# A change to a kernel

A Trainium2 kernel in raw Bass. Each change is traced through the code before it is run; then its result is given, and at the end why.

## The inputs

From the reference program:

~~~python
D_MODEL = 1024
BATCH = 1
SEQ = 256
DEPTH = 2
CHUNK = 64
N_A_LAYERS = DEPTH // 2
N_B_LAYERS = DEPTH - N_A_LAYERS
SSM_EXPAND = 2
D_INNER = SSM_EXPAND * D_MODEL
SSM_HEAD_DIM = 64
SSM_HEADS = D_INNER // SSM_HEAD_DIM
SSM_GROUPS = 8
SSM_HEADS_PER_GROUP = SSM_HEADS // SSM_GROUPS
D_STATE = 128
D_CONV = 4
CONV_DIM = D_INNER + 2 * SSM_GROUPS * D_STATE
D_IN_PROJ = 2 * D_INNER + 2 * SSM_GROUPS * D_STATE + SSM_HEADS
DT_MIN = 1e-3
DT_MAX = 1e-1
SB_HEADS = 16
SB_HEAD_DIM = D_MODEL // SB_HEADS
SB_WIDTH = SB_HEADS * SB_HEAD_DIM
Q_BLOCK = 128
D_FF = 4 * D_MODEL
DEEPNORM_ALPHA = (2 * DEPTH) ** 0.25
DEEPNORM_BETA = (8 * DEPTH) ** -0.25
LN_EPS = 1e-5
RMS_EPS = 1e-5
DEPTH_2 = 1
H_A = 8
HD_A = 64
W_A = H_A * HD_A
MOBA_BLOCK = 256
MOBA_TOPK = 3
Q_CHUNK = 64
NUM_BUCKETS = 32
MAX_EXACT = NUM_BUCKETS // 2
MAX_DISTANCE = 128
H_B = 4
HD_B = 128
W_B = H_B * HD_B
CONV_K = 4
DN_CHUNK = 64
N_GROUPS = 4
EXPERTS_PER_GROUP = 8
TOPK_IN_GROUP = 2
D_FF_EXPERT = 256
def setup_inputs(seed=0):
    out = dict(first_inputs(seed))
    for name, value in second_inputs(seed + 1).items():
        if name != "x":
            out[name + "_2"] = value
    return out
def setup_inputs(seed=0):
    import zlib
    import numpy as np
    out = dict(_drawn_inputs(seed))
    spreads = {}
    factors = {'ssm_conv_b': 3.473,
     'rel_bias_2': 3.225,
     'final_norm_w_2': 7.716,
     'norm1_w_2': 8.0,
     'norm2_w_2': 5.204,
     'b_mod_2': 3.135,
     'onorm_w_2': 8.0,
     'b_rg_2': 8.0,
     'b_re_2': 45.626}
    for name, (base, spread) in spreads.items():
        noise = np.random.default_rng([zlib.crc32(name.encode()), seed]).standard_normal(out[name].shape)
        drawn = base * np.exp(spread * noise) if base else spread * noise
        out[name] = jnp.asarray(drawn.astype(out[name].dtype))
    for name, factor in factors.items():
        out[name] = (out[name] * factor).astype(out[name].dtype)
    return out
~~~

## The kernel

This version passes the check below. Parts that the changes do not touch are left out, as marked.

~~~python
from contextlib import ExitStack
import concourse.bass as bass
from concourse import mybir
F32 = mybir.dt.float32
F32R = mybir.dt.float32r
ACT = mybir.ActivationFunctionType
ALU = mybir.AluOpType
AX_X = mybir.AxisListType.X
P = 128
T = 256
TT = T // P
D = 1024
KD = D // P
# ... lines 14 to 24 left out
EXPERTS = 32
# ... lines 26 to 28 left out
RING = 6
# ... lines 30 to 39 left out
CONST = {}
# ... lines 41 to 58 left out
ROWS_W = _n
# ... lines 60 to 67 stand in the diff
    return 24 * g + (half if n == 0 else 3 * n - 1 + half)
def down_index(e):
    g, n = divmod(e, 8)
# ... lines 71 to 93 left out
def gate_up_at(e, half):
    return at("moe", gate_up_index(e, half))
def down_at(e):
    return at("moe", down_index(e))
RAW_FROM = gate_up_at(0, 1) + 1
# ... lines 99 to 111 left out
    return at(("k", "q")[i % 2], i // 2)
# ... lines 113 to 120 stand in the diff
HALF_DONE = {(0, 0): 1, (1, 0): 2, (1, 1): 3, (2, 0): 4, (3, 0): 5, (3, 1): 6}
DT_AFTER = 9
def unit_half(t, c):
    return t[:, :].rearrange("p (k f) -> p k f", k=KD)[:, :, c * P:(c + 1) * P]
def wait(eng, sem, value):
    if isinstance(value, int) and value <= 0:
        return
    eng.wait_ge(sem, value)
# ... lines 129 to 135 left out
def build(nc, x, weights, small, consts, levels, onehot, cols, rows, ln_rows, rms_rows, b_mod, rel_bias, out):
    with ExitStack() as ctx:
        def mem(name, kib, shape, dt=F32):
            return nc.alloc_sbuf_tensor_at(name, shape, dt, offset=16512 + int(kib * 1024))
# ... lines 140 to 142 left out
        PS = ctx.enter_context(nc.psum_tensor("banks", [P, 8, 512], F32))
# ... lines 144 to 156 left out
        ident = const[:, slice(*CONST["ident"])]
        anti = const[:, slice(*CONST["anti"])]
        triu_ones = const[:, slice(*CONST["triu_ones"])]
        triu, ones = triu_ones[:, 0:128], triu_ones[:, 128:256]
        mask_neg = const[:, slice(*CONST["mask_neg"])]
        later = const[:, slice(*CONST["later"])]
        before = const[:, slice(*CONST["before"])]
# ... lines 164 to 170 left out
        ms8, rs8 = tiny[:, 42:50], tiny[:, 50:58]
# ... lines 172 to 183 left out
        X = mem("X", 184, [P, TT, D_INNER])
# ... lines 185 to 199 left out
        pre = mem("pre_norm", 176, [P, TT, D])
# ... lines 201 to 256 left out
        mm_a = mem("mix", 176, [P, TT, D])
        bg_rows = mem("beta_rows", 194, [8, T])
        lg = mem("logits", 176, [P, TT, 36])
# ... lines 260 to 284 stand in the diff
        gbuf = [mem(f"gate_silu{b}", 188 + 2 * b, [P, 512]) for b in range(2)]
# ... lines 286 to 294 left out
        S = Signals()
# ... lines 296 to 301 left out
        def bank(n, m=1):
# ... lines 303 to 335 left out
        def _(act):
# ... lines 337 to 460 left out
            def rows_high(m, t):
                act.wait_ge(S["rows_tr"], 2 * m + t + 1)
                for e in range(2):
                    last = A(aTh[e][:, :, t * P:(t + 1) * P], tr_bank(0, 2 + t)[:, 2 * e:2 * e + 2, :], ACT.Copy)
                last.then_inc(S["act_hi"], 1)
# ... lines 466 to 516 left out
            def kq_read(i, bank):
                act.wait_ge(S["unit_done"], kq_at(i) + 1)
                dst, scale = ((kT, 1.0), (qT, 0.125))[i % 2]
# ... lines 520 to 642 left out
            def s_exp(n):
                act.wait_ge(S["att_top"], SB_PAIRS + n + 1)
                wait(act, S["att_second"], SB_PAIRS + n - 1)
                for c, (b, e) in enumerate(((0, P), (P, 384))):
                    A(prob[n % 2][:, b:e], zbuf[n % 2][:, b:e][:, ::-1], ACT.Exp, bias=nmx[:, 2 * n + c:2 * n + c + 1],
                      accum_out=sums[:, 2 * n + c:2 * n + c + 1]).then_inc(S["att_weight"], 1)
# ... lines 649 to 706 left out
            for t in range(TT):
                act.wait_ge(S["delta_tr"], 7 + t + 1)
                A(ybTh[:, :, t * P:(t + 1) * P], tr_bank(0, 4 + t), ACT.Copy).then_inc(S["yb_hi"], 1)
            def normed_high(t):
                A(hnh[:, t, :], hn[:, t, :], ACT.Copy).then_inc(S["hn_hi"], 1)
# ... lines 712 to 732 left out
            for t in range(TT):
                A(route[:, 1, t, 0:4], lg[:, t, 0:4], ACT.Exp, bias=rsc[:, 2 + t:3 + t], accum_out=rsc[:, 4 + t:5 + t]
# ... lines 735 to 759 stand in the diff
                            last = A(eT[:, :, 64 * n:64 * n + 64], PS[:, 1, 128 * n:128 * n + 128].rearrange(
                                "p (c s) -> p c s", c=2), ACT.Copy)
                    else:
                        last = A(eT[:, :, :], PS[:, 1, 0:T].rearrange("p (c s) -> p c s", c=2), ACT.Copy)
# ... lines 764 to 774 stand in the diff
                    act.wait_ge(*unit_ready(v))
# ... lines 776 to 782 stand in the diff
                            split_m(gate_up_at(e, half))
                        act.wait_ge(S["unit_done"], gate_up_at(e, 1) + 1)
# ... lines 785 to 787 left out
                    A(eTh[e % 2][:, :, :], PS[:, 2, :].rearrange("p (c t) -> p c t", c=2), ACT.Copy
                      ).then_inc(S["act_hi"], 1)
                    if e % 2:
                        split_m(down_at(e - 1))
# ... lines 792 to 798 stand in the diff
                every()
# ... lines 800 to 806 stand in the diff
                act.wait_ge(S["ms_sum"], TT + t + 1)
                rms_root(t, 2 * t)
        @block.tensor
        def _(pe):
            mm = pe.matmul
            def product(out, a, b, start, stop):
                mm(out, a[0], b[0], start=start, stop=False)
                mm(out, a[0], b[1], start=False, stop=False)
                return mm(out, a[1], b[0], start=False, stop=stop)
            def split_unit(u, ks):
                pe.wait_ge(S["w_lo_done"], u + 1)
                v = u - RAW_FROM
                parts = (hi[u % RING], lo[u % RING]) if v < 0 else (hi_m[v % 2], lo_m[v % RAW_RING])
                return [t[:, :].rearrange("p (k f) -> p k f", k=ks) for t in parts]
# ... lines 821 to 877 left out
            hT = tiles(hTh, hTl)
# ... lines 879 to 998 left out
            out_tile(1, 1).then_inc(S["unit_done"], 1)
            out_tile(5, 0)
            group_sums(GROUPS - 1)
            out_tile(5, 1).then_inc(S["unit_done"], 1)
# ... lines 1003 to 1005 left out
            out_tile(7, 0).then_inc(S["tile_done"], 1)
            out_tile(3, 1).then_inc(S["unit_done"], 1)
            out_tile(7, 1, lambda last: to_T_half(0, 0, h, 0, 0)).then_inc(S["unit_done"], 1)
# ... lines 1009 to 1044 left out
                up_tile(1, 0, lambda: to_T_half(1, 0, h, 4 * r - 4, 0)).then_inc(S["rows_done"], 1)
                to_T_half(1, 1, h, 4 * r - 4, 0)
                up_tile(0, 1).then_inc(S["unit_done"], 1)
# ... lines 1048 to 1060 left out
                down_tile(CHUNKS - 1, 0, half_signal).then_inc(S["tile_done"], 1)
                down_tile(CHUNKS - 2, 1).then_inc(S["unit_done"], 1)
                down_tile(CHUNKS - 1, 1, last_middle).then_inc(S["unit_done"], 1)
# ... lines 1064 to 1080 left out
                v_tile(n, 1).then_inc(S["unit_done"], 1)
# ... lines 1082 to 1086 left out
            def sb_scores(p):
# ... lines 1088 to 1094 left out
                for c in range(2):
                    own = PS[:, 2 * (p % 2) + c, :].rearrange("p (n k) -> p n k", k=P)[:, 0:3:2, :]
# ... lines 1097 to 1122 left out
            v_tile(2, 1).then_inc(S["unit_done"], 1)
            sb_scores(1)
            v_tile(3, 0)
            v_tile(3, 1).then_inc(S["unit_done"], 1)
# ... lines 1127 to 1141 left out
                    o_tile(0, 1).then_inc(S["unit_done"], 1)
# ... lines 1143 to 1149 left out
            o_tile(2, 1).then_inc(S["unit_done"], 1)
            sb_values(SB_PAIRS - 1)
            o_tile(1, 0).then_inc(S["half_done"], 1)
            o_tile(3, 0).then_inc(S["tile_done"], 1)
            o_tile(1, 1).then_inc(S["unit_done"], 1)
            o_tile(3, 1, lambda last: to_T_half(0, 0, h, 8, 0)).then_inc(S["unit_done"], 1)
# ... lines 1156 to 1179 left out
                va_zb_tile(n, 1).then_inc(S["unit_done"], 1)
            va_zb_tile(3, 0)
            va_zb_tile(3, 1).then_inc(S["unit_done"], 1)
# ... lines 1183 to 1353 left out
            up_b_tile(1, 0).then_inc(S["tile_done"], 1)
            up_b_tile(0, 1).then_inc(S["unit_done"], 1)
            to_T_tile(5, 0, mm_a, 20, 0)
            up_b_tile(1, 1).then_inc(S["unit_done"], 1)
# ... lines 1358 to 1365 left out
            wout2_tile(3, 0).then_inc(S["tile_done"], 1)
            for n in range(2):
                wout2_tile(n, 1).then_inc(S["unit_done"], 1)
            to_T_tile(6, 0, hn, 24, 0)
            for n in range(2, 4):
                wout2_tile(n, 1).then_inc(S["unit_done"], 1)
            def logits(t):
                pe.wait_ge(S["tr_lo"], 24 + 2 * t + 2)
                return small_tile(PS[:, 0, 64 * t:64 * t + 36], t, 40, 36)
# ... lines 1375 to 1388 stand in the diff
                for k in range(KD):
                    x = [f(k)[:, 0:P] for f in hT]
                    product(PS[:, 0, 0:36], x, [s[:, k, 40:76] for s in (wsh, wsl)], k == 0, k == KD - 1)
                    if k < 4:
                        product(PS[:, DENSE[0], :], x, [s[:, k, :] for s in w], k == 0, False)
            logits_and_dense()
            to_T_tile(6, 1, hn, 24, 0)
# ... lines 1396 to 1413 stand in the diff
                    return raw_m[v % RAW_RING][:, :].rearrange("p (k f) -> p k f", k=ks)
                def gate_up(p):
                    g, j = divmod(p, 4)
                    x = hgT[g % 2]
                    for half in range(2):
                        if p == 0:
                            w = raw_unit(half, 4).rearrange("p k (i h f) -> p k h i f", i=2, h=2)
                            own = [(64, [w[:, k, h, :, :] for k in range(4)]) for h in range(2)]
                        else:
                            own = [(128 * j + 64 * n, [raw_unit(6 * p - 2 + 2 * n + half, 4)[:, k, :] for k in range(4)])
                                   for n in range(2)]
                        for k in range(4):
                            kk = 4 * half + k
                            if p == 0:
                                pe.wait_ge(*((S["ch_dve"], kk // 2 + 1) if kk % 2 else (S["ch_act"], kk // 2 + 1)))
                            for n, (c, w) in enumerate(own):
                                o = PS[64 * n:64 * n + 64, 0, 0:256 if p == 0 else 512]
                                last = mm(o, x[:, kk, c:c + 64], w[k], start=kk == 0, stop=kk == 7)
# ... lines 1432 to 1442 stand in the diff
                        pe.wait_ge(S["gu_done"], 2)
# ... lines 1444 to 1450 stand in the diff
                        last = pe.transpose(PS[:, 1, o:o + P], ge[:, c * P:(c + 1) * P], ident)
                    last.then_inc(S["e_tr"], 1)
# ... lines 1453 to 1461 stand in the diff
                            for n in range(2):
                                o = PS[64 * n:64 * n + 64, DOWN_BANKS[c], :]
                                last = mm(o, eT[:, k, 64 * n:64 * n + 64], w[n][:, k, 512 * c:512 * c + 512],
# ... lines 1465 to 1484 stand in the diff
                    if j == 0 and g:
                        pe.wait_ge(S["ch_act"], 4 * g + 4)
                        pe.wait_ge(S["ch_dve"], 4 * g + 4)
# ... lines 1488 to 1504 stand in the diff
                    pe.wait_ge(S["gu_done"], gated_by(e))
                    if e:
                        pe.wait_ge(S["act_lo"], 32 + e)
# ... lines 1508 to 1512 left out
                def down(e):
                    pe.wait_ge(S["act_lo"], 32 + e + 1)
                    unit_N(down_at(e), tiles(eTh[e % 2], eTl[e % 2]), 0, 2, outs, e == 0, e == EXPERTS - 1)
                pe.wait_ge(S["mod_read"], 12)
                for e in range(EXPERTS):
# ... lines 1518 to 1523 left out
                    if e % 2:
# ... lines 1525 to 1531 stand in the diff
                every()
        @block.vector
        def _(dve):
            tt, ts, stt = dve.tensor_tensor, dve.tensor_scalar, dve.scalar_tensor_tensor
# ... lines 1536 to 1542 left out
            def tr_low(r, n, bank):
                dve.wait_ge(S["tr_hi"], 4 * r + n + 1)
                a = (slice(None), slice(4 * (n % 2), 4 * (n % 2) + 4), slice(n // 2 * P, (n // 2 + 1) * P))
                tt(hTl[a], tr_bank(n, bank), hTh[a].bitcast(F32), ALU.subtract).then_inc(S["tr_lo"], 1)
# ... lines 1547 to 1552 left out
            def softplus(out, n, s, before=0):
                dve.wait_ge(s, before + 1)
# ... lines 1555 to 1559 left out
                dve.wait_ge(s, before + 2)
# ... lines 1561 to 1663 left out
            def halves():
                return [(c, slice(512 * c, 512 * c + 512)) for c in range(2)]
            def ln_part(r, t, c, last_unit, banks):
                if c == 1:
                    dve.wait_ge(*(S["tile_done"], r + 1) if t == 0 else (S["unit_done"], last_unit))
# ... lines 1669 to 1709 left out
            def rows_low(m, t):
                dve.wait_ge(S["act_hi"], CHUNKS * m + t + 1)
                for e in range(2):
                    c = slice(t * P, (t + 1) * P)
                    last = tt(aTl[e][:, :, c], tr_bank(0, 2 + t)[:, 2 * e:2 * e + 2, :], aTh[e][:, :, c].bitcast(F32),
                              ALU.subtract)
                last.then_inc(S["act_lo"], 1)
# ... lines 1717 to 1969 left out
            for m in range(1, 7):
                for t in range(TT):
                    dve.wait_ge(S["v_mm"], 2 * m + t - 1)
                    b = slice(4 * t, 4 * t + 4)
                    x, bank = (Xi, 2 + t) if m < 6 else (XiT, 4 + t)
# ... lines 1975 to 2011 left out
                dve.wait_ge(*(S["tile_done"], 5) if t == 0 else (S["unit_done"], at("wout2")))
# ... lines 2013 to 2024 left out
                dve.wait_ge(*(S["tile_done"], 6) if t == 0 else (S["unit_done"], at("moe")))
# ... lines 2026 to 2051 left out
            dve.wait_ge(S["small_mm"], 5 + 1)
            tt(lg[:, :, :], PS[:, 0, 0:128].rearrange("p (t n) -> p t n", t=TT)[:, :, 0:36],
               rr["b_route"].rearrange("p (o n) -> p o n", o=1).to_broadcast([P, TT, 36]), ALU.add
               ).then_inc(S["small_read"], 1)
            dve.wait_ge(S["small_read"], 5 + 1)
            step(dve.reduce_max(rsc[:, 0:2], lg[:, :, 0:4], axis=AX_X))
            ts(rsc[:, 2:4], rsc[:, 0:2], -1.0, None, ALU.mult).then_inc(S["rt_max"], 1)
            oh_g, leg, oh1, oh2 = route[:, 0, :, 0:4], route[:, 2, :, :], route[:, 3, :, :], route[:, 4, :, :]
            first_best(oh_g, lg[:, :, 0:4], rsc[:, 0:2], rsc[:, 6:8], 4)
            for t in range(TT):
                g4 = oh_g[:, t, :].rearrange("p (g o) -> p g o", o=1).to_broadcast([P, 4, 8])
# ... lines 2063 to 2070 left out
            tt(rsc[:, 10:12], rsc[:, 10:12], rsc[:, 8:10], ALU.subtract).then_inc(S["rt_max"], 1)
            step(tt(leg, oh1, oh2, ALU.add))
# ... lines 2073 to 2105 stand in the diff
            step(dve.reciprocal(rsc[:, 12:14], rsc[:, 12:14]))
# ... lines 2107 to 2109 left out
            step(tt(oh1, oh1, oh2, ALU.add))
            for t in range(TT):
# ... lines 2112 to 2144 stand in the diff
                            ).then_inc(S["yg_sb"], 1)
# ... lines 2146 to 2155 stand in the diff
                    dve.wait_ge(S["w_hi_done"], u + 1)
                    tt(lo_m[v % RAW_RING][:, :], raw_m[v % RAW_RING][:, :], hi_m[v % 2][:, :].bitcast(F32), ALU.subtract
                       ).then_inc(S["w_lo_done"], 1)
                for e in range(EXPERTS):
# ... lines 2160 to 2167 left out
                    dve.wait_ge(S["act_hi"], 32 + e + 1)
                    tt(eTl[e % 2][:, :, :], PS[:, 2, :].rearrange("p (c t) -> p c t", c=2), eTh[e % 2][:, :, :].bitcast(F32),
                       ALU.subtract).then_inc(S["act_lo"], 1)
# ... lines 2171 to 2174 left out
                for t in range(TT):
                    for c, s in halves():
# ... lines 2177 to 2185 stand in the diff
                every()
# ... lines 2187 to 2197 left out
        def _(pool):
# ... lines 2199 to 2205 left out
            pool.memset(mhalf, -0.5).then_inc(S["pool_init"], 1)
            pool.wait_ge(S["pool_init"], 1)
# ... lines 2208 to 2250 left out
            pool.dma_start(rms_row[1][:, :], rms_rows[:, D:2 * D].to_broadcast([P, D])).then_inc(S["rms_rows_in"], 16)
# ... lines 2252 to 2263 left out
            for t in range(TT):
                pool.wait_ge(S["kk_read"], t + 1)
                a = Ub[:, 4 * t:4 * t + 4, :]
                pool.tensor_tensor(a, a, wide(before), ALU.mult).then_inc(S["kk_masked"], 1)
# ... lines 2268 to 2278 left out
            pool.tensor_tensor(rs8, rs8, mhalf, ALU.pow).then_inc(S["o_rstd"], 1)
# ... lines 2280 to 2286 stand in the diff
def _tiles(w, k):
# ... lines 2288 to 2380 left out
~~~

## The check

Each version is built for the chip and then run in the instruction-level simulator with its race detector on. The run must end, and the outputs must be finite and agree with the reference within bounds. A version can fail by a data race, a semaphore race, a deadlock, NaN or inf, wrong values, a read of memory that it has not written, or a refusal by the build. The simulator fills memory that was never written with NaN and refuses most reads of bytes that still belong to an earlier tile. The race detector takes semaphore waits and drains, with what follows from them, as order. Queue order serves between TensorE's matmuls and transposes, except in the row-tile case below; on another engine it does not order a compute instruction's write after an earlier compute instruction's read, whatever the distance. It also counts as data races, when nothing orders them, two engines on one PSUM bank and 32-partition quadrant, reads included; two matmuls from different row tiles of one tiling mode into one bank and quadrant; and two Pool instructions in which different Q7 cores both read or both write the same 16 partitions, the cores being counted from each operand's start partition. A wait on an engine's compute instruction covers its earlier compute instructions. Most reads of SBUF or PSUM bytes last written under another tensor's name are refused, padding included.

## Change 1, to the kernel above

~~~diff
--- before.py
+++ after.py
@@ -60,8 +60,8 @@
 SMALL_W = 76
 TABLE_W = 384
 SLOTS = 64
-CROWD = SLOTS
-RAW_RING = 12
+CROWD = 2 * SLOTS
+RAW_RING = 11
 EXPERT_PAIRS = 16
 def gate_up_index(e, half):
     g, n = divmod(e, 8)
@@ -113,8 +113,9 @@
 O_BANKS = ((5, 1), (0, 3))
 DENSE = (4, 3)
 DOWN_BANKS = (2, 7)
-FIRST_CHUNK_BANKS = (2, 7, 5, 6)
-OUT_Y = ((3, 4), (5, 6))
+FIRST_CHUNK_BANKS = (2, 7, 6)
+GROUP_Y = (3, 4)
+ROW_BANKS = (5, 6)
 OUT_BANKS = ((1, 7), (2, 3))
 X_BANKS = (4, 0, 2, 3)
 L2_ORDER = (1, 2, 3, 0)
@@ -260,25 +261,33 @@
         route = mem("route_tmp", 176.5, [P, 5, TT, 8])
         rsc = tiny[:, 128:144]
         le = mem("route_le", 177.75, [P, TT, 32])
-        comb = mem("combine", 178, [P, TT, 32])
+        place_comb = mem("place_combine", 181, [P, 2, TT, EXPERTS])
+        place, comb = place_comb[:, 0, :, :], place_comb[:, 1, :, :]
         hnh = mem("normed_hi", 160, [P, TT, D], F32R)
         hnl = mem("normed_lo", 168, [P, TT, D], F32R)
-        picked = mem("picked", 178.25, [P, TT, EXPERTS])
-        place = mem("places", 178.5, [P, TT, EXPERTS])
-        slots = mem("slot_numbers", 181, [P, SLOTS])
+        picked = mem("picked", 178.25, [P, TT, EXPERTS + 4])
+        group_place = mem("group_places", 178.75, [P, TT, 4])
+        slots = mem("slot_numbers", 183.5, [P, P])
         slot_w = mem("slot_weights", 182, [P, EXPERT_PAIRS])
-        top = mem("fullest", 182.25, [P, 1])
+        top = mem("fullest", 182.25, [P, 2])
         most = mem("most", 182.5, [P, 1], mybir.dt.int32)
-        unread_sum = mem("unread_sum", 183, [P, T])
-        choose = [mem(f"choose{b}", 128 + 4 * b, [P, TT, 8, SLOTS], F32R) for b in range(2)]
-        weigh = mem("weigh", 203, [P, TT, 8, SLOTS])
+        unread_sum = mem("unread_sum", 183, [P, P])
+        row_pc = mem("row_place_combine", 182.75, [P, 16])
+        own = mem("group_rows", 202, [P, TT, P], F32R)
+        ownT = [mem(f"group_rows_T{b}", 179 + b, [P, T], F32R) for b in range(2)]
+        rows_hi, rows_lo = mem("row_values_hi", 128, [P, D], F32R), mem("row_values_lo", 132, [P, D], F32R)
+        choose0 = mem("choose_first", 205, [P, TT, SLOTS])
+        choose = mem("choose", 205.5, [P, 8, SLOTS], F32R)
+        weigh = mem("weigh", 203, [P, 8, SLOTS])
+        yg_at = 16 * ((RAW_FROM + 5) % RING) + 8
+        gyh, gyl = mem("group_y_hi", yg_at, [P, D], F32R), mem("group_y_lo", yg_at + 4, [P, D], F32R)
         hgT = [mem("group_T0", 104, [P, KD, 8 * SLOTS]), mem("group_T1", 136, [P, KD, 8 * SLOTS])]
         ysum = mem("pair_y", 152, [P, D])
         yh, yl = mem("pair_y_hi", 184, [P, D], F32R), mem("pair_y_lo", 188, [P, D], F32R)
         sg = mem("pair_silu", 194, [P, 256])
         ge = mem("pair_gated", 195, [P, 256])
         eT = mem("pair_gated_T", 200, [P, 2, P])
-        spread = [mem(f"spread{b}", 201 + b, [P, T], F32R) for b in range(2)]
+        spread = [mem(f"spread{b}", 201 + b / 2, [P, P], F32R) for b in range(2)]
         raw_m = [mem(f"raw_m{i}", raw_slot_kib(i), [P, UNIT]) for i in range(RAW_RING)]
         lo_m = [mem(f"w_lo_m{i}", raw_slot_kib(i), [P, UNIT], F32R) for i in range(RAW_RING)]
         hi_m = [mem(f"w_hi_m{b}", 160 + 8 * b, [P, UNIT], F32R) for b in range(2)]
@@ -735,25 +744,47 @@
                   ).then_inc(S["small_act"], 1)
             act.wait_ge(S["rt_max"], 2)
             A(rsc[:, 10:12], rsc[:, 10:12], ACT.Exp).then_inc(S["small_act"], 1)
+            def rows_high(g):
+                for c in range(2):
+                    act.wait_ge(S["rows_done"], 2 + 2 * g + c + 1)
+                    A(rows_hi[:, 512 * c:512 * c + 512], PS[:, ROW_BANKS[c], :], ACT.Copy).then_inc(S["hn_hi"], 1)
+            rows_high(0)
             act.wait_ge(S["unit_done"], gate_up_at(0, 1) + 1)
             for t in range(TT):
                 A(gbuf[0][:, 256 * t:256 * t + 256], PS[:, DENSE[t], 0:256], ACT.Silu).then_inc(S["g_silu"], 1)
             def chunk(g, n, bank):
                 act.wait_ge(S["ch_mm"], 8 * g + n + 1)
                 A(hgT[g % 2][:, n, :], PS[:, bank, :], ACT.Copy).then_inc(S["ch_act"], 1)
+            def own_T(g):
+                act.wait_ge(S["rows_tr"], 4 + g + 1)
+                A(ownT[g % 2][:, :], PS[:, ROW_BANKS[0], 0:T], ACT.Copy).then_inc(S["small_act"], 1)
+            def group_high(g):
+                for c in range(2):
+                    act.wait_ge(S["sc_mm"], 8 * g + 6 + c + 1)
+                    A(gyh[:, 512 * c:512 * c + 512], PS[:, GROUP_Y[c], :], ACT.Copy).then_inc(S["act_hi"], 1)
             def sparse():
                 for n in range(0, KD, 2):
-                    chunk(0, n, FIRST_CHUNK_BANKS[n % 4])
+                    chunk(0, n, FIRST_CHUNK_BANKS[n % 3])
+                    if n == 0:
+                        own_T(0)
                 for p in range(EXPERT_PAIRS):
                     g, j = divmod(p, 4)
                     w = 128 if p == 0 else 256
                     act.wait_ge(S["unit_done"], RAW_FROM + (2 if p == 0 else 6 * p + 2))
                     A(sg[:, 0:w], PS[:, 0, 0:w], ACT.Silu).then_inc(S["g_silu"], 1)
                     act.wait_ge(S["st_mm"], p + 1)
-                    A(unread_sum[:, :], PS[:, 1, T:2 * T], ACT.Copy, accum_out=slot_w[:, p:p + 1]
+                    A(unread_sum[:, :], PS[:, 1, T:T + P], ACT.Copy, accum_out=slot_w[:, p:p + 1]
                       ).then_inc(S["pair_act"], 1)
                     if g < 3:
-                        chunk(g + 1, 2 * j, DOWN_BANKS[0])
+                        if j == 0:
+                            rows_high(g + 1)
+                        elif j == 1:
+                            chunk(g + 1, 0, DOWN_BANKS[0])
+                        elif j == 2:
+                            chunk(g + 1, 2, DOWN_BANKS[0])
+                            chunk(g + 1, 4, ROW_BANKS[0])
+                        else:
+                            chunk(g + 1, 6, DOWN_BANKS[0])
                     act.wait_ge(S["e_tr"], p + 1)
                     if p == 0:
                         for n in range(2):
@@ -764,11 +795,17 @@
                     last.then_inc(S["pair_act"], 1)
                     if p == EXPERT_PAIRS - 1:
                         act.preload_act_table_set("natural_log_exp_and_others")
+                    if g < 3 and j == 3:
+                        own_T(g + 1)
+                    if g and j == 0:
+                        group_high(g - 1)
                     for c in range(2):
                         s = slice(512 * c, 512 * c + 512)
                         act.wait_ge(S["yg_sb"], 2 * p + c + 1)
-                        wait(act, S["sc_mm"], p)
+                        if p:
+                            act.wait_ge(S["sc_mm"], 2 * p - 1 + c)
                         A(yh[:, s], ysum[:, s], ACT.Copy).then_inc(S["yg_hi"], 1)
+                group_high(3)
             def every():
                 def split_m(u):
                     v = u - RAW_FROM
@@ -776,7 +813,7 @@
                     act.wait_ge(S["unit_done"], u - 1)
                     A(hi_m[v % 2][:, :], raw_m[v % RAW_RING][:, :], ACT.Copy).then_inc(S["w_hi_done"], 1)
                 act.wait_ge(S["rt_done"], 2)
-                act.wait_ge(S["ch_mm"], 4)
+                act.wait_ge(S["rows_done"], 4)
                 for e in range(EXPERTS):
                     if e:
                         for half in range(2):
@@ -792,7 +829,7 @@
                         split_m(down_at(e))
                 act.preload_act_table_set("natural_log_exp_and_others")
             act.wait_ge(S["small_read"], 6 + 1)
-            crowd = act.value_load(most[0:1, 0:1], min_val=0, max_val=T)
+            crowd = act.value_load(most[0:1, 0:1], min_val=0, max_val=2 * T)
             with act.If(crowd <= CROWD):
                 sparse()
             with act.Else():
@@ -800,7 +837,7 @@
             for c in range(2):
                 for t in range(TT):
                     s = slice(512 * c, 512 * c + 512)
-                    act.wait_ge(S["moe_done"], 2 * c + t + 1)
+                    act.wait_ge(S["moe_done"], 12 + 2 * c + t + 1)
                     A(pre[:, t, s], h[:, t, s], ACT.Square, accum_out=ms8[:, 2 * t + c:2 * t + c + 1]
                       ).then_inc(S["rms_sq"], 1)
             for t in range(TT):
@@ -1375,14 +1412,14 @@
             def dense(half, t, middle=None):
                 return tile_N(gate_up_at(0, half), t, hT, 4 * half, 4, [[PS[:, b, :] for b in DENSE]], half == 0,
                               half == 1, middle)
-            def ranks(last):
+            def ranks():
                 pe.wait_ge(S["rt_done"], 1)
                 m = [picked[:, t, :] for t in range(TT)]
-                mm(PS[:, 2, 0:32], before, m[0], start=True, stop=True)
-                mm(PS[:, 2, 32:64], ones, m[0], start=True, stop=False)
-                mm(PS[:, 2, 32:64], before, m[1], start=False, stop=True)
-                mm(PS[:, 2, 64:96], ones, m[0], start=True, stop=False)
-                mm(PS[:, 2, 64:96], ones, m[1], start=False, stop=True).then_inc(S["small_mm"], 1)
+                mm(PS[:, 2, 0:36], before, m[0], start=True, stop=True)
+                mm(PS[:, 2, 36:72], ones, m[0], start=True, stop=False)
+                mm(PS[:, 2, 36:72], before, m[1], start=False, stop=True)
+                mm(PS[:, 2, 72:108], ones, m[0], start=True, stop=False)
+                mm(PS[:, 2, 72:108], ones, m[1], start=False, stop=True).then_inc(S["small_mm"], 1)
             def logits_and_dense():
                 pe.wait_ge(S["tr_lo"], 24 + 2)
                 w = split_unit(gate_up_at(0, 0), 4)
@@ -1396,18 +1433,45 @@
             dense(1, 0)
             logits(1).then_inc(S["small_mm"], 1)
             dense(0, 1).then_inc(S["unit_done"], 1)
-            dense(1, 1, ranks).then_inc(S["unit_done"], 1)
+            def group_rows(g):
+                pe.wait_ge(S["select"], 3 * g + 1)
+                if g:
+                    for t in range(TT):
+                        last = mm(PS[:, 1, 384:400], own[:, t, :].bitcast(F32), place_comb[:, :, t, 8 * g:8 * g + 8],
+                                  start=t == 0, stop=t == 1)
+                    last.then_inc(S["small_mm"], 1)
+                else:
+                    pe.wait_ge(S["rt_done"], 2)
+                    first_rows(0)
+                for c in range(2):
+                    for t in range(TT):
+                        for i, part in enumerate((hnh, hnl)):
+                            last = mm(PS[:, ROW_BANKS[c], :], own[:, t, :], part[:, t, 512 * c:512 * c + 512],
+                                      start=t == 0 and i == 0, stop=t == 1 and i == 1)
+                    last.then_inc(S["rows_done"], 1)
+            def first_rows(n):
+                for t in range(TT):
+                    last = mm(PS[:, 1, 384 + 8 * n:392 + 8 * n], own[:, t, :].bitcast(F32), place_comb[:, n, t, 0:8],
+                              start=t == 0, stop=t == 1)
+                last.then_inc(S["small_mm"], 1)
+            def rows_T(g):
+                for t in range(TT):
+                    last = pe.transpose(PS[:, ROW_BANKS[0], t * P:(t + 1) * P], own[:, t, :].bitcast(F32), ident)
+                last.then_inc(S["rows_tr"], 1)
             def chunk(g, n, bank):
-                for t in range(TT):
-                    for i, part in enumerate((hnh, hnl)):
-                        last = mm(PS[:, bank, :], part[:, t, n * P:(n + 1) * P],
-                                  choose[g % 2][:, t, :, :].rearrange("p e s -> p (e s)"),
-                                  start=t == 0 and i == 0, stop=t == 1 and i == 1)
+                for i, part in enumerate((rows_hi, rows_lo)):
+                    last = mm(PS[:, bank, :], part[:, n * P:(n + 1) * P], choose[:, :, :].rearrange("p e s -> p (e s)"),
+                              start=i == 0, stop=i == 1)
                 last.then_inc(S["ch_mm"], 1)
-            pe.wait_ge(S["hn_lo"], 2)
-            pe.wait_ge(S["select"], 1)
-            for n in range(4):
-                chunk(0, n, FIRST_CHUNK_BANKS[n])
+            w = split_unit(gate_up_at(0, 1), 4)
+            for k in range(4):
+                if k == 1:
+                    ranks()
+                if k == 3:
+                    pe.wait_ge(S["hn_lo"], 2)
+                    group_rows(0)
+                last = product(PS[:, DENSE[1], :], [f(4 + k)[:, P:T] for f in hT], [s[:, k, :] for s in w], False, k == 3)
+            last.then_inc(S["unit_done"], 1)
             def sparse():
                 def raw_unit(v, ks):
                     pe.wait_ge(*unit_ready(v))
@@ -1432,11 +1496,9 @@
                         last.then_inc(S["unit_done"], 3 if p and half else 1)
                 def spread_T(p):
                     g, j = divmod(p, 4)
-                    pe.wait_ge(S["select"], 2 * g + 2)
-                    for t in range(TT):
-                        last = pe.transpose(PS[:, 1, T + t * P:T + (t + 1) * P],
-                                            weigh[:, t, 2 * j:2 * j + 2, :].rearrange("p e s -> p (e s)"), ident)
-                    last.then_inc(S["st_mm"], 1)
+                    pe.wait_ge(S["select"], 3 * g + 3)
+                    pe.transpose(PS[:, 1, T:T + P], weigh[:, 2 * j:2 * j + 2, :].rearrange("p e s -> p (e s)"), ident
+                                 ).then_inc(S["st_mm"], 1)
                 def gated_T(p):
                     pe.wait_ge(S["s_ready"], p + 1)
                     if p == 0:
@@ -1444,7 +1506,7 @@
                         for c in range(2):
                             for t in range(TT):
                                 mm(PS[:, 1, 64 * c:64 * c + 64], ubuf[0][:, 256 * t + c * P:256 * t + (c + 1) * P],
-                                   choose[0][:, t, 0, :].bitcast(F32), start=t == 0, stop=t == 1)
+                                   choose0[:, t, :], start=t == 0, stop=t == 1)
                     pe.wait_ge(S["gu_done"], 2 + p + 1)
                     for c in range(1 if p == 0 else 2):
                         o = P if p == 0 else c * P
@@ -1453,9 +1515,10 @@
                 def down(p):
                     pe.wait_ge(S["pair_act"], 2 * p + 2)
                     wait(pe, S["yg_sb"], 2 * p)
-                    if p < 12:
-                        pe.wait_ge(S["ch_act"], 4 + p + 1)
-                        pe.wait_ge(S["ch_dve"], 4 + p + 1)
+                    g, j = divmod(p, 4)
+                    if g < 3 and j:
+                        pe.wait_ge(S["ch_act"], 4 * g + 4 + (1, 2, 4)[j - 1])
+                        pe.wait_ge(S["ch_dve"], 4 * g + 4 + (1, 2, 4)[j - 1])
                     w = [raw_unit(6 * p + 2 + n, 2) for n in range(2)]
                     for c in range(2):
                         for k in range(2):
@@ -1465,20 +1528,35 @@
                                           start=k == 0, stop=k == 1)
                         last.then_inc(*((S["half_down"], 1) if c == 0 else (S["unit_done"], 2)))
                 def scattered(p):
+                    g, j = divmod(p, 4)
+                    if g and j == 0:
+                        pe.wait_ge(S["act_lo"], 32 + 2 * g)
                     for c in range(2):
                         pe.wait_ge(S["yg_lo"], 2 * p + c + 1)
-                        for t in range(TT):
-                            for i, part in enumerate((yh, yl)):
-                                last = mm(PS[:, OUT_Y[t][c], :], spread[p % 2][:, t * P:(t + 1) * P],
-                                          part[:, 512 * c:512 * c + 512], start=p == 0 and i == 0,
-                                          stop=p == EXPERT_PAIRS - 1 and i == 1)
-                            if p == EXPERT_PAIRS - 1:
-                                last.then_inc(S["sc_mm"], 1)
-                    if p < EXPERT_PAIRS - 1:
+                        for i, part in enumerate((yh, yl)):
+                            last = mm(PS[:, GROUP_Y[c], :], spread[p % 2][:, :], part[:, 512 * c:512 * c + 512],
+                                      start=j == 0 and i == 0, stop=j == 3 and i == 1)
                         last.then_inc(S["sc_mm"], 1)
-                for n in range(4, KD):
-                    pe.wait_ge(*((S["ch_dve"], n // 2 - 1) if n % 2 else (S["ch_act"], n // 2 - 1)))
-                    chunk(0, n, FIRST_CHUNK_BANKS[n % 4])
+                def to_tokens(g, c, banks):
+                    pe.wait_ge(S["act_lo"], 32 + 2 * g + c + 1)
+                    for t in range(TT):
+                        for i, part in enumerate((gyh, gyl)):
+                            last = mm(PS[:, banks[t], :], ownT[g % 2][:, t * P:(t + 1) * P],
+                                      part[:, 512 * c:512 * c + 512], start=i == 0, stop=i == 1)
+                        last.then_inc(S["tile_done"], 1)
+                def row_chunks(g, first, banks):
+                    pe.wait_ge(S["select"], 3 * g + 2)
+                    for n in range(2):
+                        chunk(g, first + n, banks[n])
+                pe.wait_ge(S["select"], 2)
+                pe.wait_ge(S["hn_lo"], 2 + 2)
+                for n in range(KD):
+                    if n >= 3:
+                        pe.wait_ge(S[("ch_act", "ch_dve")[(n - 3) % 2]], (n - 3) // 2 + 1)
+                    chunk(0, n, FIRST_CHUNK_BANKS[n % 3])
+                    if n == 1:
+                        rows_T(0)
+                first_rows(1)
                 pe.wait_ge(S["mod_read"], 12)
                 for p in range(EXPERT_PAIRS):
                     g, j = divmod(p, 4)
@@ -1488,17 +1566,37 @@
                     gate_up(p)
                     spread_T(p)
                     if g < 3:
-                        wait(pe, S["yg_sb"], 2 * p)
-                        pe.wait_ge(S["select"], 2 * g + 3)
-                        for n in range(2):
-                            chunk(g + 1, 2 * j + n, DOWN_BANKS[n])
-                    if g == 3:
+                        if j == 0:
+                            pe.wait_ge(S["small_act"], 8 + g + 1)
+                            group_rows(g + 1)
+                        else:
+                            wait(pe, S["yg_sb"], 2 * p)
+                            if j == 1:
+                                pe.wait_ge(S["hn_lo"], 2 + 2 * (g + 1) + 2)
+                            row_chunks(g + 1, (0, 2, 6)[j - 1], DOWN_BANKS)
+                        if j == 2:
+                            wait(pe, S["moe_done"], 4 * g)
+                            row_chunks(g + 1, 4, ROW_BANKS)
+                        if j == 3:
+                            pe.wait_ge(S["ch_act"], 4 * (g + 1) + 3)
+                            rows_T(g + 1)
+                    if g and j == 1:
+                        to_tokens(g - 1, 0, ROW_BANKS)
+                    early = g == 3 and j != 1
+                    if early:
                         scattered(p - 1)
                     gated_T(p)
-                    if 0 < p < 12:
+                    if p and not early:
                         scattered(p - 1)
+                    if g and j == 1:
+                        pe.wait_ge(S["moe_done"], 4 * (g - 1) + 2)
+                        to_tokens(g - 1, 1, ROW_BANKS)
                     down(p)
                 scattered(EXPERT_PAIRS - 1)
+                pe.wait_ge(S["moe_done"], 12)
+                to_tokens(3, 0, ROW_BANKS)
+                pe.wait_ge(S["yg_sb"], 2 * EXPERT_PAIRS)
+                to_tokens(3, 1, DOWN_BANKS)
             def every():
                 outs = [[PS[:, 3 + 2 * c + t, :] for t in range(TT)] for c in range(2)]
                 def transposes(e):
@@ -1525,7 +1623,7 @@
                         down(e - 1)
                         down(e)
             pe.wait_ge(S["small_read"], 6 + 1)
-            crowd = pe.value_load(most[0:1, 0:1], min_val=0, max_val=T)
+            crowd = pe.value_load(most[0:1, 0:1], min_val=0, max_val=2 * T)
             with pe.If(crowd <= CROWD):
                 sparse()
             with pe.Else():
@@ -2073,33 +2171,39 @@
             def spread_over(dst, t, e8):
                 g4 = oh_g[:, t, :].rearrange("p (g o) -> p g o", o=1).to_broadcast([P, 4, 8])
                 e4 = e8[:, t, :].rearrange("p (o e) -> p o e", o=1).to_broadcast([P, 4, 8])
-                return tt(dst[:, t, :].rearrange("p (g e) -> p g e", g=4), g4, e4, ALU.mult)
+                return tt(dst[:, t, 0:EXPERTS].rearrange("p (g e) -> p g e", g=4), g4, e4, ALU.mult)
+            dve.tensor_copy(picked[:, :, EXPERTS:EXPERTS + 4], oh_g)
             for t in range(TT):
                 last = spread_over(picked, t, leg)
             last.then_inc(S["rt_done"], 1)
             normed_low(1)
             dve.wait_ge(S["small_mm"], 6 + 1)
             dve.wait_ge(S["rt_done"], 1)
-            step(stt(place[:, :, :].rearrange("p t e -> p (t e)"), picked[:, :, :].rearrange("p t e -> p (t e)"), -1000.0,
-                     PS[:, 2, 0:64], ALU.mult, ALU.add))
-            step(dve.reduce_max(top[:, :], PS[:, 2, 64:96], axis=AX_X))
-            dve.tensor_copy(most[:, :], top[:, :]).then_inc(S["small_read"], 1)
-            def choose_slots(g):
+            ranked = PS[:, 2, 0:72].rearrange("p (t e) -> p t e", t=TT)
+            step(stt(group_place[:, :, :], picked[:, :, EXPERTS:EXPERTS + 4], -1000.0, ranked[:, :, EXPERTS:EXPERTS + 4],
+                     ALU.mult, ALU.add))
+            dve.wait_ge(S["pool_init"], 3 + 1)
+            def own_rows(g):
                 for t in range(TT):
-                    last = tt(choose[g % 2][:, t, :, :],
-                              slots[:, :].rearrange("p (o s) -> p o s", o=1).to_broadcast([P, 8, SLOTS]),
-                              place[:, t, 8 * g:8 * g + 8].rearrange("p (e o) -> p e o", o=1).to_broadcast([P, 8, SLOTS]),
-                              ALU.is_equal)
+                    last = ts(own[:, t, :], slots[:, :], group_place[:, t, g:g + 1], None, ALU.is_equal)
                 last.then_inc(S["select"], 1)
+            own_rows(0)
+            step(stt(place[:, :, :], picked[:, :, 0:EXPERTS], -1000.0, ranked[:, :, 0:EXPERTS], ALU.mult, ALU.add))
+            step(dve.reduce_max(top[:, 0:1], PS[:, 2, 72:104], axis=AX_X))
+            step(dve.reduce_max(top[:, 1:2], PS[:, 2, 104:108], axis=AX_X))
+            step(stt(top[:, 0:1], top[:, 0:1], 2.0, top[:, 1:2], ALU.mult, ALU.max))
+            dve.tensor_copy(most[:, :], top[:, 0:1]).then_inc(S["small_read"], 1)
+            for t in range(TT):
+                ts(choose0[:, t, :], slots[:, 0:SLOTS], place[:, t, 0:1], None, ALU.is_equal)
+            def choose_slots():
+                tt(choose[:, :, :], slots[:, 0:SLOTS].rearrange("p (o s) -> p o s", o=1).to_broadcast([P, 8, SLOTS]),
+                   row_pc[:, 0:8].rearrange("p (e o) -> p e o", o=1).to_broadcast([P, 8, SLOTS]), ALU.is_equal
+                   ).then_inc(S["select"], 1)
             def weigh_slots(g):
-                dve.wait_ge(S["select"], 2 * g + 1)
-                for t in range(TT):
-                    last = tt(weigh[:, t, :, :], choose[g % 2][:, t, :, :].bitcast(F32),
-                              comb[:, t, 8 * g:8 * g + 8].rearrange("p (e o) -> p e o", o=1).to_broadcast([P, 8, SLOTS]),
-                              ALU.mult)
-                last.then_inc(S["select"], 1)
-            dve.wait_ge(S["pool_init"], 3 + 1)
-            choose_slots(0)
+                dve.wait_ge(S["select"], 3 * g + 2)
+                tt(weigh[:, :, :], choose[:, :, :].bitcast(F32),
+                   row_pc[:, 8:16].rearrange("p (e o) -> p e o", o=1).to_broadcast([P, 8, SLOTS]), ALU.mult
+                   ).then_inc(S["select"], 1)
             dve.wait_ge(S["small_act"], 5 + 3)
             step(ts(rsc[:, 12:14], rsc[:, 10:12], 1.0, None, ALU.add))
             step(tt(rsc[:, 12:14], rsc[:, 12:14], rsc[:, 4:6], ALU.mult))
@@ -2112,33 +2216,69 @@
                 last = spread_over(comb, t, oh1)
             last.then_inc(S["rt_done"], 1)
             dve.wait_ge(S["rt_done"], 2)
+            def rows_low(g):
+                for c, s in halves():
+                    dve.wait_ge(S["hn_hi"], 2 + 2 * g + c + 1)
+                    tt(rows_lo[:, s], PS[:, ROW_BANKS[c], :], rows_hi[:, s].bitcast(F32), ALU.subtract
+                       ).then_inc(S["hn_lo"], 1)
             def chunk(g, n, bank):
                 dve.wait_ge(S["ch_mm"], 8 * g + n + 1)
                 dve.tensor_copy(hgT[g % 2][:, n, :], PS[:, bank, :]).then_inc(S["ch_dve"], 1)
+            def group_low(g):
+                for c, s in halves():
+                    dve.wait_ge(S["act_hi"], 32 + 2 * g + c + 1)
+                    tt(gyl[:, s], PS[:, GROUP_Y[c], :], gyh[:, s].bitcast(F32), ALU.subtract).then_inc(S["act_lo"], 1)
+            def add_rows(g, c, banks):
+                s = slice(512 * c, 512 * c + 512)
+                for t in range(TT):
+                    dve.wait_ge(S["tile_done"], 6 + 4 * g + 2 * c + t + 1)
+                    if g:
+                        dve.wait_ge(S["moe_done"], 4 * (g - 1) + 2 * c + t + 1)
+                    tt(h[:, t, s], h[:, t, s], PS[:, banks[t], :], ALU.add).then_inc(S["moe_done"], 1)
             def sparse():
+                dve.wait_ge(S["small_mm"], 7 + 1)
+                step(dve.tensor_copy(row_pc[:, 0:8], PS[:, 1, 384:392]))
+                choose_slots()
+                rows_low(0)
                 for n in range(1, KD, 2):
-                    chunk(0, n, FIRST_CHUNK_BANKS[n % 4])
+                    chunk(0, n, FIRST_CHUNK_BANKS[n % 3])
                     if n == 3:
                         for t in range(TT):
                             dve.wait_ge(S["g_silu"], t + 1)
                             s = slice(256 * t, 256 * t + 256)
                             tt(ubuf[0][:, s], PS[:, DENSE[t], 256:512], gbuf[0][:, s], ALU.mult).then_inc(S["gu_done"], 1)
+                dve.wait_ge(S["small_mm"], 8 + 1)
+                step(dve.tensor_copy(row_pc[:, 8:16], PS[:, 1, 392:400]))
                 weigh_slots(0)
-                choose_slots(1)
+                dve.wait_ge(S["rows_tr"], 4 + 1)
+                own_rows(1)
                 for p in range(EXPERT_PAIRS):
                     g, j = divmod(p, 4)
                     w = 128 if p == 0 else 256
                     dve.wait_ge(S["g_silu"], 2 + p + 1)
                     tt(ge[:, 0:w], PS[:, 0, w:2 * w], sg[:, 0:w], ALU.mult).then_inc(S["gu_done"], 1)
                     dve.wait_ge(S["pair_act"], 2 * p + 1)
-                    wait(dve, S["sc_mm"], p - 1)
-                    ts(spread[p % 2][:, :], PS[:, 1, T:2 * T], 0.0, None, ALU.is_gt).then_inc(S["s_ready"], 1)
+                    wait(dve, S["sc_mm"], 2 * p - 2)
+                    ts(spread[p % 2][:, :], PS[:, 1, T:T + P], 0.0, None, ALU.is_gt).then_inc(S["s_ready"], 1)
                     if g < 3:
-                        chunk(g + 1, 2 * j + 1, DOWN_BANKS[1])
-                    if j == 3 and g < 3:
-                        weigh_slots(g + 1)
-                        if g < 2:
-                            choose_slots(g + 2)
+                        if j == 0:
+                            rows_low(g + 1)
+                            dve.wait_ge(S["small_mm"], 9 + g + 1)
+                            step(dve.tensor_copy(row_pc[:, :], PS[:, 1, 384:400]))
+                            dve.wait_ge(S["ch_mm"], 8 * g + 8)
+                            choose_slots()
+                        elif j == 1:
+                            chunk(g + 1, 1, DOWN_BANKS[1])
+                        elif j == 2:
+                            chunk(g + 1, 3, DOWN_BANKS[1])
+                            chunk(g + 1, 5, ROW_BANKS[1])
+                        else:
+                            chunk(g + 1, 7, DOWN_BANKS[1])
+                    if g and j == 0:
+                        group_low(g - 1)
+                    if g and j == 1:
+                        add_rows(g - 1, 0, ROW_BANKS)
+                        add_rows(g - 1, 1, ROW_BANKS)
                     for c, s in halves():
                         dve.wait_ge(*((S["half_down"], p + 1) if c == 0 else (S["unit_done"], RAW_FROM + 6 * p + 4)))
                         stt(ysum[:, s], PS[:, DOWN_BANKS[c], :], slot_w[:, p:p + 1], mod[:, 5, s], ALU.mult, ALU.mult
@@ -2146,10 +2286,14 @@
                     for c, s in halves():
                         dve.wait_ge(S["yg_hi"], 2 * p + c + 1)
                         tt(yl[:, s], ysum[:, s], yh[:, s].bitcast(F32), ALU.subtract).then_inc(S["yg_lo"], 1)
-                for c, s in halves():
-                    for t in range(TT):
-                        dve.wait_ge(S["sc_mm"], EXPERT_PAIRS - 1 + 2 * c + t + 1)
-                        tt(h[:, t, s], h[:, t, s], PS[:, OUT_Y[t][c], :], ALU.add).then_inc(S["moe_done"], 1)
+                    if g < 3 and j == 3:
+                        weigh_slots(g + 1)
+                        if g < 2:
+                            dve.wait_ge(S["rows_tr"], 4 + g + 1 + 1)
+                            own_rows(g + 2)
+                group_low(3)
+                add_rows(3, 0, ROW_BANKS)
+                add_rows(3, 1, DOWN_BANKS)
             def every():
                 def split_m(u):
                     v = u - RAW_FROM
@@ -2177,9 +2321,10 @@
                         step(tt(pre[:, t, s], PS[:, 3 + 2 * c + t, :], mod[:, 5, s], ALU.mult))
                 for c, s in halves():
                     for t in range(TT):
-                        tt(h[:, t, s], h[:, t, s], pre[:, t, s], ALU.add).then_inc(S["moe_done"], 1)
+                        tt(h[:, t, s], h[:, t, s], pre[:, t, s], ALU.add
+                           ).then_inc(S["moe_done"], 1 if c or t else 12 + 1)
             dve.wait_ge(S["small_read"], 6 + 1)
-            crowd = dve.value_load(most[0:1, 0:1], min_val=0, max_val=T)
+            crowd = dve.value_load(most[0:1, 0:1], min_val=0, max_val=2 * T)
             with dve.If(crowd <= CROWD):
                 sparse()
             with dve.Else():
@@ -2280,7 +2425,7 @@
             pool.wait_ge(S["unit_done"], at("wout2"))
             pool.dma_start(h[:, :, :], h_dram.rearrange("(t p) d -> p t d", p=P)).then_inc(S["h_copy"], 16)
             pool.wait_ge(S["h_half"], 24 + 4)
-            pool.iota(slots[:, :], pattern=[[1, SLOTS]], base=-1000, channel_multiplier=0,
+            pool.iota(slots[:, :], pattern=[[1, P]], base=-1000, channel_multiplier=0,
                       allow_small_or_imprecise_dtypes=True).then_inc(S["pool_init"], 1)
             pool.dma_start(final_row[:, :], rms_rows[:, 2 * D:3 * D].to_broadcast([P, D])).then_inc(S["lev_in"], 16)
             pool.wait_ge(S["pool_init"], 3 + 1)
~~~

### Trace

1. Hunks in order.
- Constants: `CROWD` becomes 128 and `RAW_RING` 11.
- Banks: first chunks use (2, 7, 6), `GROUP_Y` (3, 4), `ROW_BANKS` (5, 6).
- SBUF: new `place_comb`, `group_place`, `row_pc`, `own`, `ownT`, `rows_hi/lo`, `choose0`, `gyh/gyl`; `choose`, `weigh`, `spread`, `slots`, `picked`, `top` and `unread_sum` change size or place.
- ACT: `rows_high`, `own_T`, `group_high`, a new chunk order, `sc_mm` waits at 2p-1+c, `moe_done` offset by 12.
- PE: `ranks` over 36 columns, then `group_rows`, `first_rows`, `rows_T`, `row_chunks`, `to_tokens`, and a new loop.
- DVE: `own_rows`, `choose_slots`, `weigh_slots`, `rows_low`, `group_low`, `add_rows`.
- Pool: iota over 128 numbers.

2. SBUF around 176 to 208 KiB. `picked` is 288 B from 178.25, ending at 178.53; `group_place` starts at 178.75. `ownT` fills 179 to 181, `place_comb` 181 to 181.5, `slot_w` 182, `top` 182.25, `most` 182.5, `row_pc` 182.75, `unread_sum` 183 to 183.5, `slots` 183.5 to 184. `spread` fills 201 to 202, `own` 202 to 203, `weigh` 203 to 205, `choose0` 205 to 205.5, `choose` 205.5 to 207.5. The top byte is 16512 + 212480 = 228992, below 229376. These do not overlap. `raw_slot_kib` is left out, so its layout is not judged.

3. Does the slot arithmetic hold? A picked place is rank - 1000, and `slots` runs from -1000 to -873. Rows beyond the group's size have all-zero columns in `own`, giving `row_pc` 0, which matches no slot. Unpicked experts give rank >= 0, also no match. `crowd` is max(2 x fullest expert, fullest group), at most 512, and the bound `2 * T` is 512. At most 128 means 64 tokens per expert and 128 per group. The values fit.

4. Is `ranks` consistent? Columns 0:36, 36:72 and 72:108 of bank 2 hold the two tiles and the totals. DVE reads 0:72, 72:104 and 104:108 after `small_mm` 7. The groups run one after another, so no `start` clears an open sum. `picked[:, :, 32:36]` is written before the increment of `rt_done`. Closed.

5. Startup order. PE `group_rows(0)` waits `select` 1 and `rt_done` 2. DVE reaches `rt_done` 2 after `small_act` 8, which ACT gives before `rows_high(0)`. No wait in this chain needs the unfinished dense tile in bank 3. `first_rows(0)` makes `small_mm` 8. DVE copies `PS[:, 1, 384:392]` and then raises `select` to 2, for which PE waits before its chunks. `first_rows(1)` therefore writes bank 1 only after that copy, and makes `small_mm` 9, the DVE's `8 + 1`.

6. First chunks. Chunk 0 goes to bank 2, 1 to 7, 2 to 6, and chunk 3 waits `ch_act` 1. Bank 6 held rows, but PE waited `hn_lo` 4, so both ACT and DVE have read them. `rows_T(0)` writes bank 5 under the same wait. ACT's `own_T(0)` waits `rows_tr` 5 and makes `small_act` 9. DVE's `own_rows(1)` rewrites `own` after `small_mm` 9 and `rows_tr` 5, which cover PE's reads, and makes `select` 4 after `weigh_slots(0)` made 3.

7. Loop, p=0, bank 1. PE issues `gate_up(0)`, then `spread_T(0)`: a transpose into `PS[:, 1, T:T + P]` with `st_mm` to 1. ACT then waits `st_mm` 1 and runs `A(unread_sum[:, :], PS[:, 1, T:T + P], ACT.Copy, accum_out=...)`. DVE waits `pair_act` 1 and reads the same columns into `spread[0]`, raising `s_ready` to 1. In the older code PE's next write to bank 1 was `gated_T`, behind `pe.wait_ge(S["s_ready"], p + 1)`.

8. The new code puts `group_rows(1)` between them. Its waits are `pe.wait_ge(S["small_act"], 8 + g + 1)`, which is 9, and `pe.wait_ge(S["select"], 3 * g + 1)`, which is 4. Its first instruction is `mm(PS[:, 1, 384:400], own[:, t, :]...)`, on bank 1 and all 128 partitions. Does either wait imply that ACT's read is over? `small_act` 9 comes from `own_T(0)`, which ACT runs inside its first-chunk loop, before p=0. `select` 4 comes from `own_rows(1)`, which DVE also runs before its loop. Neither follows the `unread_sum` copy or the `spread` read.

9. Could the order go the other way, matmul first and reads after? ACT needs only `st_mm` 1, raised by the transpose before the matmul. DVE needs `pair_act` 1 from ACT. Neither waits `small_mm` 10 before reading T:T+P; DVE takes that wait later, ahead of its `row_pc` copy. Disjoint columns (256:384 against 384:400) do not help: the Trainium skill's PSUM page says different addresses in one bank and quadrant still collide, and that access is to be guarded by bank and quadrant. The check counts it too.

10. Does it recur? At p=4 `group_rows(2)` waits `small_act` 10, from `own_T(1)` at p=3, and `select` 7, from `own_rows(2)` at the end of DVE's p=3. ACT's bank 1 read for p=4 is later than both. p=8 is the same. The pair is unordered three times.

11. Remaining places. `rows_high(1)` rewrites `rows_hi` after `rows_done` 5, behind PE's chunk reads. Row banks at p=0: bank 5 is covered by `small_act` 9, bank 6 by `gate_up(0)`'s chunk waits. `group_high(0)` at p=4 waits `sc_mm` 8, reached by `scattered(3)` before `down(4)`. At p=5 `to_tokens(0, 1, ...)` waits `moe_done` 2; DVE reaches `add_rows(0, 0)` after `s_ready` and before needing `down(5)`, so there is no cycle. `rows_T(1)` waits `ch_act` 7, reached by chunks 0, 2 and 4. The end waits `moe_done` 12 plus 4, matching the 12 + 1 first increment in `every`.

12. Weighing: placement, values and progress appear sound in the printed lines. The fault expected first is PE's matmul into bank 1 in `group_rows(1)` against ACT's read of bank 1 (and DVE's after it) at p=0. No wait orders them on any schedule, so a PSUM bank race should be reported once the sparse branch runs.

Verdict before the run: it fails with a data race (chance of passing: 6 in 100).

### Result

The version failed with a data race.

~~~text
PsumBankConflict: PSUM bank conflict (core 0): Activation READ(banks) and the earlier PE WRITE(banks) both use PSUM bank 1, partitions 0-31, and nothing orders them: the earlier instruction is PE instruction #6131 and engine Activation is only synchronized with PE instructions through #6129.
Prior Instruction I-9648 :  PE Matmult out=[dt.float32@banks_set+896:[[4096, 128], [1, 16]]] in=[dt.float32@place_combine_170_set+40:[[128, 128], [64, 2], [1, 8]], dt.float32@group_rows_181_set+128:[[256, 128], [1, 128]]] start_tensor_calc=False stop_tensor_calc=True tile_size=(128, 128) tile_position=(0, 0)  update:S[small_mm]++1
Current Instruction I-1976 : ACT Activation wait:S[st_mm]>=1 out=[dt.float32@unread_sum_179_set:[[128, 128], [1, 128]], dt.float32@slot_weights_176_set:[[16, 128], [1, 1]]] in=[dt.float32@banks_set+768:[[4096, 128], [1, 128]], 0, 1, 0] func=ActivationFunctionType.Copy  update:S[pair_act]++1
~~~

## Trying a fix

Steps 7 to 10 found it: PE's `small_mm` matmul at `banks_set+896` is `group_rows(1)`; ACT's `unread_sum` copy waits only `st_mm` 1. Afterwards `gated_T` likewise races DVE's `row_pc` read. Finally, `to_tokens(3, 1, ...)` reads `ownT[1]` at 180 KiB while ACT's Square may write `pre` there.

~~~diff
--- before.py
+++ after.py
@@ -807,4 +807,5 @@
                         A(yh[:, s], ysum[:, s], ACT.Copy).then_inc(S["yg_hi"], 1)
                 group_high(3)
+                act.wait_ge(S["tile_done"], 6 + 4 * 4)
             def every():
                 def split_m(u):
@@ -1569,4 +1570,5 @@
                         if j == 0:
                             pe.wait_ge(S["small_act"], 8 + g + 1)
+                            pe.wait_ge(S["s_ready"], p + 1)
                             group_rows(g + 1)
                         else:
@@ -1586,4 +1588,6 @@
                     if early:
                         scattered(p - 1)
+                    if g < 3 and j == 0:
+                        pe.wait_ge(S["select"], 3 * g + 5)
                     gated_T(p)
                     if p and not early:
~~~

`s_ready` p + 1 follows both reads of the spread columns. `select` 3g + 5 comes from `choose_slots`, behind the `row_pc` copy, so `gated_T` and ACT's later `eT` read follow it. `tile_done` 22 covers the last `ownT` reads before Square. DVE reaches both counts from work PE has already issued, so no cycle appears. The risk left is an overlap in the unprinted `raw_slot_kib` layout or another hidden race. Chance of passing: 77 in 100.

The patched version passed the check.

The run confirms that the patch passes with all three waits; it tested none alone, so neither the `row_pc` nor the `ownT` finding is proven separately, and the patched version was not run on a chip. The patch cures the fault. It gives up the overlap of `group_rows(g + 1)` with the spread reads, and `gated_T` at p = 0, 4 and 8 now waits for all of `choose_slots`, more than the `row_pc` copy alone needs.

## Why change 1 failed

The deciding rule, in the check's text and the Trainium skill's PSUM page, goes by bank and quadrant, so disjoint columns give no protection. Before the change, PE's next bank 1 write was `gated_T`, behind `s_ready`.

By the printed lines, `ownT` needs the same care over SBUF bytes: a write over a buffer must come after another engine's last read of it.

On a chip, by the skill page, an overlap raises `PSUM_COLLISION` and mostly corrupts the read, here the slot weights. Not run on a chip.

The trace in hindsight. Steps 7 to 9 decided it, and the message confirms them down to `st_mm` 1. One finding in step 12 is false: "placement, values and progress appear sound". `pre[:, 1, 0:512]` covers 180 to 182 KiB, and ACT's Square writes it after `moe_done` 14, a count that does not cover `to_tokens(3, 1, DOWN_BANKS)`. Step 2 compared the new buffers with each other, not with `pre`. Steps 7 to 10 also stopped at the spread columns and did not follow DVE's `row_pc` copy to `gated_T`. No run reported either of these, since the bank conflict came first; the patched version orders both. The p=4 and p=8 recurrences in step 10 were likewise not reported by a run. Step 2 left the `raw_slot_kib` layout unjudged.

To carry over. When a small matmul is inserted between a PSUM producer and its readers on other engines, check that a wait orders it against each of those readers, one way or the other, wherever they share a bank and quadrant, even where the columns differ; then check the next write against the new matmul's own reader. When new buffers are placed, compare them also with older tensors still written later at the same addresses.
